# A change to a kernel

A Trainium2 kernel in raw Bass. Each change is traced through the code before it is run; then its result is given, and at the end why.

## The inputs

From the reference program:

~~~python
D_MODEL = 1024
BATCH = 1
SEQ = 256
DEPTH = 1
HEAD_DIM = 64
SB_HEADS = 8
DIL_GROUPS = ((128, 1), (512, 4), (2048, 16))
DIL_HEADS_PER_GROUP = 4
N_DIL_GROUPS = len(DIL_GROUPS)
DIL_HEADS = DIL_HEADS_PER_GROUP * N_DIL_GROUPS
SB_WIDTH = SB_HEADS * HEAD_DIM
DIL_WIDTH = DIL_HEADS * HEAD_DIM
DIL_OUT_WIDTH = DIL_HEADS_PER_GROUP * HEAD_DIM
IN_COLS = 3 * SB_WIDTH + 3 * DIL_WIDTH + 2 * D_MODEL
Q_BLOCK = 128
ROPE_THETA = 10000.0
PEER_HEADS = 8
PEER_NKEYS = 128
PEER_EXPERTS = PEER_NKEYS * PEER_NKEYS
PEER_QDIM = 256
PEER_HALF = PEER_QDIM // 2
PEER_TOPK = 16
PEER_TOKEN_CHUNK = 128
N_MOD = 6
EPS = 1e-6
PLE_DIM = 256
SGU_CHUNK = 128
SGU_GROUPS = 8
SGU_WIDTH = D_MODEL
SGU_GROUP_DIM = SGU_WIDTH // SGU_GROUPS
ATT_HEADS = 16
ATT_WIDTH = ATT_HEADS * HEAD_DIM
MOBA_BLOCK = 256
MOBA_TOPK = 3
Q_CHUNK = 64
REL_BUCKETS = 32
REL_MAX_DIST = 1024
D_FF = 4 * D_MODEL
SPLITS = (SGU_WIDTH, SGU_WIDTH, ATT_WIDTH, ATT_WIDTH, ATT_WIDTH, D_MODEL, D_MODEL)
def setup_inputs(seed=0):
    out = dict(first_inputs(seed))
    for name, value in second_inputs(seed + 1).items():
        if name != "x":
            out[name + "_2"] = value
    return out
def setup_inputs(seed=0):
    import zlib
    import numpy as np
    out = dict(_drawn_inputs(seed))
    spreads = {}
    factors = {'b_ada': 5.446,
     'g_mix': 8.0,
     'g_ffn': 6.124,
     'ln_v_g_2': 4.943,
     'ln_v_b_2': 8.0,
     'norm_ple_g_2': 26.278}
    for name, (base, spread) in spreads.items():
        noise = np.random.default_rng([zlib.crc32(name.encode()), seed]).standard_normal(out[name].shape)
        drawn = base * np.exp(spread * noise) if base else spread * noise
        out[name] = __import__('jax').numpy.asarray(drawn.astype(out[name].dtype))
    for name, factor in factors.items():
        out[name] = (out[name] * factor).astype(out[name].dtype)
    return out
~~~

## The kernel

This version passes the check below. Parts that the changes do not touch are left out, as marked.

~~~python
from contextlib import ExitStack
import numpy as np
import concourse.bass as bass
from concourse import mybir
F32 = mybir.dt.float32
U32 = mybir.dt.uint32
ALU = mybir.AluOpType
ACT = mybir.ActivationFunctionType
AX = mybir.AxisListType
P = 128
T, D = 256, 1024
TT, KC = T // P, D // P
HD = 64
SBW, DILW = 512, 768
SB_PAIRS = SBW // P
# ... lines 16 to 18 left out
NH, NK, TOPK = 8, 128, 16
NU = TT * NH
# ... lines 21 to 24 left out
EPS = 1e-6
SCALE = HD ** -0.5
GELU_A, GELU_C = 0.044715, float(np.sqrt(2.0 / np.pi))
# ... lines 28 to 35 stand in the diff
BANKS = ("M0", "M1", "SA", "S0", "S1", "T0", "T1", "OT")
VECTORS = ("c", "g_mix", "g_ffn", "g_final", "norm_mix_g_2", "norm_ffn_g_2", "norm_ple_g_2", "norm_final_g_2")
FIRST = [(s, j) for lo in (0, 2) for j in (lo, lo + 1) for s in ("sq", "sk")]
FIRST += [("sv", j) for j in range(SB_PAIRS)]
FIRST += [(s, x) for x in range(6) for s in ("dq", "dk")]
FIRST += [("dv", j) for j in range(6)]
# ... lines 42 to 67 stand in the diff
    ROW.append((by, rows[by]))
    rows[by] += 1
def late_gates(phase):
    return [(("lga", "lgb")[n % 2], n // 2) for n in range(4 * (phase + 1), 4 * (phase + 2))]
SHARED = len(FIRST)
for phase in range(-1, NH - 1):
    u = phase + 3
    if phase in (3, 4):
        what = "br1" if phase == 3 else "out1"
        FIRST += [(what, c) for c in range(3)] + [(f"q{u}", 0), (what, 3), (f"q{u}", 1)] + [(what, c) for c in range(4, KC)]
    elif phase < 3:
        FIRST += late_gates(phase)[2 if phase < 0 else 0:2] + [(f"q{u}", 0), (f"q{u}", 1)] + late_gates(phase)[2:]
    else:
        FIRST += [(f"q{u}", 0), (f"q{u}", 1)]
TURNS = 0
for n in range(LEAD + QUARTERS):
    if n >= LEAD:
        FIRST.append(("w0", n - LEAD))
    if has_turn(n):
        if TURNS // TOPK + NH + 2 < NU and TURNS % TOPK in (5, 7):
            FIRST.append((f"q{TURNS // TOPK + NH + 2}", TURNS % TOPK // 7))
        TURNS += 1
assert TURNS == NH * TOPK + 1
ALONE = len(FIRST)
FIRST += [("w1", n) for n in range(QUARTERS)]
KEPT = {("q8", half): ("q7", half) for half in (0, 1)}
SLOT, BEFORE = {}, {}
loads, held = [0] * RING, [None] * RING
order = list(range(RING))
for n, name in enumerate(FIRST):
    if n == SHARED:
        order = list(range(VR, RING))
    elif n == ALONE:
        order += list(range(VR))
    if name in KEPT:
        SLOT[name] = SLOT[KEPT[name]]
        order.append(SLOT[name][0])
        continue
    s = order.pop(0)
    if name not in KEPT.values():
        order.append(s)
    loads[s] += 1
    SLOT[name] = (s, 16 * loads[s])
    BEFORE[name] = held[s]
    held[s] = name
(X3_SQ, X3_ROOT, R3, X4_SQ, X4_ROOT, R4, R4H, LN_PART, _, LN_SUM, LN_NEG, LN_SQ, LN_ROOT, LN_INV, X5_SQ, _, X5_SUM, R5,
 X6_SQ, _, X6_SUM, X6_ROOT, R6, R6H, X7_SQ, _, _, X7_SUM, X7_ROOT, R7) = range(30)
LAST = ((("ple0", 0, 512), ("ple1", 512, 1024)), (("ple0", 0, 512), ("ple1", 512, 768), ("ple1b", 768, 1024)))
class Steps:
    def __init__(self, sem):
        self.sem, self.n, self.reg, self.per, self.at = sem, 0, None, 0, 0
    def tick(self):
        self.n += 1
        return self.sem
    def now(self):
        return self.n if self.reg is None else self.reg * self.per + self.n
    def enter(self, reg, per):
        self.reg, self.per, self.at = reg, per, self.n
# ... lines 126 to 128 left out
def build(nc, A, K, out):
    with ExitStack() as ctx:
        def sb(name, shape, dt=F32):
            return ctx.enter_context(nc.sbuf_tensor(name, shape, dt))
        def sem(name):
            return ctx.enter_context(nc.semaphore(name))
# ... lines 135 to 140 left out
        tmp = sb("tmp", [P, KC, T])
        merged = sb("merged", [P, KC, T])
# ... lines 143 to 159 left out
        def carve(*shape, dt=F32):
# ... lines 161 to 164 left out
            if dt is not F32:
# ... lines 166 to 173 left out
        qs, ks = carve(SB_PAIRS, T), carve(SB_PAIRS, T)
# ... lines 175 to 177 left out
        vd = carve(TT, DILW)
        osb, odl = carve(SB_PAIRS, T), carve(DIL_HP, T)
# ... lines 180 to 190 left out
        raw = tmp[:, 0:4, :].rearrange("p (a s) t -> p a s t", s=2)
        rope_a, rope_b = tmp[:, 4:6, :], tmp[:, 6:8, :]
        at_rows = carved[0]
        own_rows = carve(OWN, 2 * D)
        h_rows0 = carve(D)
# ... lines 196 to 217 left out
        dil_neg_max, dil_sum, dil_rcp = carve(2), carve(2), carve(2)
        sub = arena[:, at_gate:at_gate + 3 * 2 * NK].rearrange("p (a b n) -> p a b n", a=3, b=2)
        squares = tmp[:, 0:4, :].rearrange("p a t -> p (a t)").rearrange("p (c t) -> p c t", t=P)
# ... lines 221 to 226 stand in the diff
        at_attention, at_second = at_rows, at_gate + 3 * 2 * NK
        carved[0] = at_second
        x_tok = carve(TT, D)
        gt2_row = carve(D)
        rel0 = carve(AH, P)
        vec_a, vec_b = carve(D), carve(D)
        h_a, h_b = carve(KC, P), carve(KC, P)
        sgu_v, sgu_u = carve(D), carve(D)
        v_att = carve(TT, D)
# ... lines 236 to 252 left out
        z2 = merged[:, 0:2, :].rearrange("p a t -> p (a t)")
        sq2 = merged[:, 2:4, :].rearrange("p a t -> p (a t)")
        sguT = tmp[:, 0:4, :].rearrange("p a t -> p (a t)").rearrange("p (c t) -> p c t", t=P)
# ... lines 256 to 266 left out
        done = {b: sem(f"done_{b}") for b in BANKS}
        free = {b: sem(f"free_{b}") for b in BANKS}
# ... lines 269 to 271 left out
        tile_in = [sem(f"tile_in{s}") for s in range(RING)]
        vec_in, ident_in, x_in, key_in, const_in, const2_in = (
            sem(n) for n in ("vec_in", "ident_in", "x_in", "key_in", "const_in", "const2_in"))
        ada_in = [sem(f"ada_in{s}") for s in range(4)]
        ada_used, ada_ready, mod_ready = sem("ada_used"), sem("ada_ready"), sem("mod_ready")
        setup_done, silu_half, silu_ready = sem("setup_done"), sem("silu_half"), sem("silu_ready")
        sq_ready = sem("sq_ready")
        scaled, h_norm1, h_norm2 = sem("scaled"), sem("h_norm1"), sem("h_norm2")
        stick_z, stick_e, stick_ln, stick_sp, stick_d, stick_p = (
            sem(n) for n in ("stick_z", "stick_e", "stick_ln", "stick_sp", "stick_d", "stick_p"))
        roped_ready = sem("roped_ready")
# ... lines 283 to 289 stand in the diff
        tables_in, mask_in, sgu_ready = sem("tables_in"), sem("mask_in"), sem("sgu_ready")
        diag2_ready, vec_a_in, vec_b_in = sem("diag2_ready"), sem("vec_a_in"), sem("vec_b_in")
        x_sum, root_3, x_mid, root_4, r4_ready = (sem(n) for n in ("x_sum", "root_3", "x_mid", "root_4", "r4_ready"))
        gelu_sq, gelu_arg, gelu_th, gelu_done = (sem(n) for n in ("gelu_sq", "gelu_arg", "gelu_th", "gelu_done"))
        ln_mean, ln_root, v_normed = sem("ln_mean"), sem("ln_root"), sem("v_normed")
        soft_max, soft_exp, soft_inverse = sem("soft_max"), sem("soft_exp"), sem("soft_inverse")
        gate_th, gate_used, merged2 = sem("gate_th"), sem("gate_used"), sem("merged2")
        x_out2, x_ff2, root_6, r6_ready = sem("x_out2"), sem("x_ff2"), sem("root_6"), sem("r6_ready")
        ple_th, ple_used, x_ple, last_sq, r7_ready = (sem(n) for n in ("ple_th", "ple_used", "x_ple", "last_sq", "r7_ready"))
        sum_ready, root_7 = sem("sum_ready"), sem("root_7")
        o_gained, o_ready = sem("o_gained"), sem("o_ready")
        rel1_in = sem("rel1_in")
        out_done = sem("out_done")
        dve_step, act_step = sem("dve_step"), sem("act_step")
        def last_tanh(lo, hi):
            return z2 if hi <= 512 else sq2[:, lo - 512:hi - 512]
        block = ctx.enter_context(nc.Block())
        def tile_view(name):
            return A[name].rearrange("t p n -> p t n")
        w_in_v = tile_view("w_in")
        w_ada_v = A["w_ada"].rearrange("t p (c n) -> t p c n", c=KC)
# ... lines 311 to 316 left out
            bank, n = use[name]
            return free[bank], n + 1
# ... lines 319 to 329 stand in the diff
        def tile_tok(t):
            return slice(t * P, (t + 1) * P)
        @block.tensor
        def _(pe):
# ... lines 334 to 347 left out
            def tile(name):
                slot, landed = SLOT[name]
                pe.wait_ge(tile_in[slot], landed)
                return ring[:, slot]
# ... lines 352 to 359 left out
            def values(name, tt, tiles):
                bank = claim_m(name)
                for t in tiles:
                    tile(t)
                lo, n = SLOT[tiles[0]][0], len(tiles)
                for c in range(KC):
                    m = mm(bank[:, 0:n * P], hT[:, c, tile_tok(tt)], ring[:, lo:lo + n, c, :],
                           start=c == 0, stop=c == KC - 1)
                finish(m, name)
# ... lines 369 to 383 left out
            def stick_scores0():
                for j in range(SB_PAIRS):
# ... lines 386 to 422 left out
            def stick_out1(g):
                bank = claim("OT", ("stick1", g))
                r = head_rows(g)
                pe.wait_ge(*emptied(("lsv", 1)))
# ... lines 427 to 482 left out
            def dil_out1(i):
                bank = claim("OT", ("dilo1", i))
                pe.wait_ge(*emptied(("dvB", 1)))
                pe.wait_ge(*emptied(("ldvA", 1)))
# ... lines 487 to 497 left out
            def tile_gate(t, name):
                bank = claim_m(name)
                w = tile(name)
                for c in range(KC):
                    m = mm(bank[:, 0:P], w[:, c, :], hT[:, c, tile_tok(t)], start=c == 0, stop=c == KC - 1)
                finish(m, name)
# ... lines 504 to 557 left out
            def half_scores(half):
                name = ("sub", 0, half)
                bank = claim(("OT", "T0")[half], name)
                pe.wait_ge(*emptied(("q0", half)))
                finish(mm(bank[:, 0:NK], qT[:, half, :], keysT[:, half, :], start=True, stop=True), name)
            def accumulate(n):
                t, at = divmod(n, NH * TOPK)
                by, i = ROW[n]
                if by == "DVE":
                    return
                first, last = at == 0, at == NH * TOPK - 1
                if first:
                    claim("T0", ("y", t, 0))
                    claim("T1", ("y", t, 1))
                pe.wait_ge(diag_ready, i + 1)
                pe.wait_ge(*landed_rows(n))
                low = mm(twin[:, 0:512], dg[:, i % 8, :], down_row(n)[:, 0:512], start=first, stop=last)
                high = mm(twin[:, 512:1024], dg[:, i % 8, :], down_row(n)[:, 512:1024], start=first, stop=last)
                if last:
                    finish(low, ("y", t, 0))
                    finish(high, ("y", t, 1))
                    pe.wait_ge(*produced(("y", t, 1)))
                    pe.sem_inc(v_used, 1)
                else:
                    high.then_inc(v_used, 1)
# ... lines 583 to 643 left out
            values(("dvA", 0), 0, four)
            dil_turn0(0, 0)
            values(("dvB", 0), 0, two)
            rotate(5)
            dil_turn0(0, 1)
            values(("dvB", 1), 1, two)
            dil_out0(0)
            ada_columns(8)
            for c in range(KC):
                tile_gate(0, ("ga", c))
                tile_gate(0, ("gb", c))
# ... lines 655 to 678 left out
            for half in range(2):
                turn_rows(0, half, f"T{half}")
            stick_scores1(0)
# ... lines 682 to 689 stand in the diff
                    stick_sums1(0)
                elif at == (-1, 8):
                    stick_out1(0)
# ... lines 693 to 713 left out
                elif phase == 3 and k % 2 == 0:
                    branches(1, k // 2)
                elif phase == 4 and k % 2 == 0:
# ... lines 717 to 721 left out
                elif at in ((5, 13), (5, 14)):
                    turn_x(0, k - 13)
                elif at in ((6, 2), (6, 3)):
# ... lines 725 to 731 stand in the diff
                        query(phase + 3, (k - 5) // 2)
                    elif k == 10:
                        scores(phase + 3)
            for n in range(NH * TOPK):
# ... lines 736 to 743 stand in the diff
            def turn(t, name, sources):
                bank = claim(turned(t, turns[0]), name)
                turns[0] += 1
                for n, src in enumerate(sources):
# ... lines 748 to 763 left out
            def last_half(number):
                for name, lo, hi in LAST[1][1:]:
                    bank = claim_m((name, 1))
                    for q in range(4):
                        w = tile(("w1", number + q)).rearrange("p c n -> p (c n)").rearrange("p (c n) -> p c n", n=512)
                        for c in range(2):
                            m = mm(bank[:, 0:hi - lo], h_b[:, 2 * q + c, :], w[:, c, lo - 512:hi - 512],
# ... lines 771 to 816 left out
            def pieces(t, w, q):
# ... lines 818 to 850 left out
                elif at in ((26, 14), (26, 15)):
                    half = q - 14
                    pe.wait_ge(x_ff2, 2 * t + half + 1)
# ... lines 854 to 860 stand in the diff
                    for n in range(2):
                        step()
                    turn(0, ("x4", 0, 1), halves(x_tok[:, 0, :], 1))
                    step()
                number = 0
                for w, (name, count) in enumerate(GROUPS):
# ... lines 867 to 872 left out
                    for q in range(count):
# ... lines 874 to 890 left out
                        step()
                        pieces(t, w, q)
            places = iter(range(LEAD + QUARTERS))
            def gather_step():
                place = next(places)
                n = NH * TOPK + place
                if place < NH * TOPK:
                    beside(n // TOPK - 1, n % TOPK)
                if has_turn(place):
                    for r in due(n):
                        accumulate(r)
# ... lines 902 to 905 left out
        def last_use(name):
            what, n = name
            if what == "q7":
                return ("q8", n)
            if what == "sv":
                return ("sv", 0)
            if what == "lsv":
                return ("lsv", 1)
            if what == "dv":
                return ("dvA", 0) if n < 4 else ("dvB", 1)
            if what == "ldv":
                return ("ldvA", 1)
            return name
        @block.sync
        def _(eng):
            eng.dma_start(vecT[:, :], K["vecT"]).then_inc(vec_in, 16)
            eng.dma_start(xT[:, :, :].rearrange("p c t -> p (c t)"), A["x"]).then_inc(x_in, 16)
            for dst, n in ((tri, "tri"), (stick_neg, "stick_neg")):
                eng.dma_start(dst, K[n]).then_inc(const_in, 16)
            def source(name):
                what, n = name
# ... lines 927 to 942 left out
            def first_tiles(lo, hi):
                for name in FIRST[lo:hi]:
                    if name in KEPT:
                        continue
                    slot, _ = SLOT[name]
                    free_slot(name, slot)
                    src = source(name)
                    n = src.shape[1]
                    eng.dma_start(ring[:, slot].rearrange("p c n -> p (c n)")[:, 0:n], src).then_inc(tile_in[slot], 16)
            def free_slot(name, slot):
                held = BEFORE[name]
                if name[0] == "w1" and slot < VR and held[0] != "w1":
                    eng.wait_ge(v_used, rows["PE"])
                    eng.wait_ge(v_added, rows["DVE"])
                elif held is None:
                    return
                elif held[0] in ("w0", "w1") and isinstance(quarter_done[held], int):
                    eng.wait_ge(w_used, quarter_done[held])
                elif held[0] in ("w0", "w1"):
                    eng.wait_ge(*produced(quarter_done[held]))
                else:
                    eng.wait_ge(*produced(last_use(held)))
# ... lines 965 to 969 left out
            eng.dma_start(keysT[:, :, :].rearrange("p a b -> p (a b)"), A["peer_keys"]).then_inc(key_in, 16)
            first_tiles(12, FIRST.index(("q9", 0)))
# ... lines 972 to 974 left out
            eng.dma_start(sguT.rearrange("p a b -> p (a b)"), A["w_sgu_spatial_2"]).then_inc(mask_in, 16)
            eng.dma_start(pT[:, :, :].rearrange("p a b -> p (a b)"), A["p_2"]).then_inc(tables_in, 16)
            eng.dma_start(rel0.rearrange("p a b -> p (a b)"), A["rel0"]).then_inc(tables_in, 16)
            eng.dma_start(bsT, A["b_sgu_spatial_2"]).then_inc(tables_in, 16)
            eng.dma_start(vec_a, A["g_final"].partition_broadcast(P)).then_inc(vec_a_in, 16)
            eng.dma_start(vec_b, A["ln_v_g_2"].partition_broadcast(P)).then_inc(vec_b_in, 16)
            first_tiles(FIRST.index(("q9", 0)), ALONE - 12)
            for n in range(VR):
# ... lines 983 to 987 left out
            eng.dma_start(rel1.rearrange("p a b -> p (a b)"), A["rel1"]).then_inc(rel1_in, 16)
            first_tiles(ALONE + RING, len(FIRST))
# ... lines 990 to 992 left out
        def _(pool):
# ... lines 994 to 999 left out
            for ch in range(4, 12):
                if ch < 6:
                    pool.wait_ge(*produced(("ada", ch - 4)))
                else:
                    pool.wait_ge(ada_used, ch - 5)
# ... lines 1005 to 1019 stand in the diff
                    gather(u * TOPK + k)
        @block.scalar
        def _(act):
            st = Steps(act_step)
            F = nc.scalar.activation
            def copy(name, dst, width=T):
                act.wait_ge(*produced(name))
                F(dst, ps[use[name][0]][:, 0:width], ACT.Copy).then_inc(released(name), 1)
            def own():
                act.wait_ge(st.sem, st.now())
# ... lines 1030 to 1046 left out
            def stick_soft1(g):
                act.wait_ge(*emptied(("score1k0", g)))
                act.wait_ge(stick_z, 2 + g + 1)
                F(ez, zm, ACT.Abs).then_inc(st.tick(), 1)
                own()
                F(ez, ez, ACT.Exp, scale=-1.0).then_inc(st.tick(), 1)
                own()
                F(ez, ez, ACT.Ln, bias=ones[:, 0:1]).then_inc(stick_ln, 1)
# ... lines 1055 to 1069 left out
            def turned0(i, h):
                copy(("turn0", i, h), pt[:, h, 0:384], 384)
            def turned1(i, h):
                for part in range(2):
                    copy(("turn1", i, h, part), pt[:, h, 384 * part:384 * (part + 1)], 384)
# ... lines 1075 to 1091 left out
            def gate_expo(u):
                s = u % 2
                act.wait_ge(best_ready, u + 1)
                F(gate_w[:, s, :], best[:, s, :], ACT.Exp, bias=gate_n[:, s, :], accum_out=gate_s[:, s, :])\
                    .then_inc(gate_exp, 1)
# ... lines 1097 to 1100 left out
            def diagonal(n):
                u, k = divmod(n, TOPK)
                by, i = ROW[n]
                if by == "DVE":
                    return
                act.wait_ge(wgt_ready, n // 2 + 1)
                if i >= 8:
                    act.wait_ge(v_used, i - 7)
                F(dg[:, i % 8, :], ident[:, :], ACT.Copy, scale=wgt[:, u % 2, k:k + 1]).then_inc(diag_ready, 1)
            def gate_tile(t, s, c, name):
                act.wait_ge(*produced(name))
                F(gate[:, t * KC + c, s, :], ps[use[name][0]][:, 0:P], ACT.Tanh, scale=0.5).then_inc(released(name), 1)
# ... lines 1113 to 1117 left out
            for c in range(KC):
                F(tmp[:, c, :], xT[:, c, :], ACT.Square).then_inc(sq_ready, 1)
            act.wait_ge(*produced("norm1"))
            F(rt[:, :], ps["SA"][:, 0:T], ACT.Sqrt, bias=eps, scale=1.0 / D).then_inc(free["SA"], 1)
            act.wait_ge(scaled, 1)
            for c in range(KC):
                F(hT[:, c, :], tmp[:, c, :], ACT.Identity, bias=mod[0][:, c:c + 1], scale=gain[:, 0, c:c + 1])\
                    .then_inc(h_norm1, 1)
            def pair_take(j):
                copy(("sq", j), qs[:, j, :])
                copy(("sk", j), ks[:, j, :])
            def dil_raw(x):
                if x > 1:
                    act.wait_ge(roped_ready, x - 1)
                copy(("dq", x), raw[:, x % 2, 0, :])
                copy(("dk", x), raw[:, x % 2, 1, :])
# ... lines 1134 to 1139 left out
            copy(("sv", 0), vs[:, 0, :], SBW)
# ... lines 1141 to 1151 left out
            copy(("dvA", 0), vd[:, 0, 0:512], 512)
            turned0(0, 0)
            copy(("dvB", 0), vd[:, 0, 512:768])
            turned0(0, 1)
            copy(("dvB", 1), vd[:, 1, 512:768])
            dil_take(0, 0)
            for c in range(KC):
                for s, name in enumerate((("ga", c), ("gb", c))):
                    gate_tile(0, s, c, name)
# ... lines 1161 to 1176 left out
            for half in range(2):
                query_take(0, half)
                copy(("sub", 0, half), sub[:, 0, half, :], NK)
            for half in range(2):
                copy(("rows", 0, half), h_rows[0][:, half * 512:(half + 1) * 512], 512)
# ... lines 1182 to 1194 stand in the diff
                    stick_take(("stick1", 0), slice(0, HD), 1)
                    stick_old(1)
                elif at == (-1, 11):
                    stick_soft1(1)
# ... lines 1199 to 1230 left out
                elif phase == 4 and k % 2 == 1:
# ... lines 1232 to 1237 left out
                elif at in ((5, 10), (5, 12)):
                    half = (k - 10) // 2
                    copy(("rows", 1, half), h_rows[1][:, half * 512:(half + 1) * 512], 512)
                elif at in ((5, 14), (5, 15)):
                    copy(("xrows", 0, k - 14), x_tok[:, 0, (k - 14) * 512:(k - 13) * 512], 512)
                elif at in ((6, 3), (6, 4)):
                    copy(("xrows", 1, k - 3), x_tok[:, 1, (k - 3) * 512:(k - 2) * 512], 512)
                elif at == (6, 6):
                    for c in range(KC):
                        m = F(gt2_diag[:, c, :], ident[:, :], ACT.Copy, scale=mod[5][:, c:c + 1])
# ... lines 1248 to 1254 stand in the diff
                    if k in (6, 8):
                        query_take(phase + 3, (k - 6) // 2)
                    elif k == 11:
                        score_take(phase + 3)
# ... lines 1259 to 1274 stand in the diff
            def root(src, dst, signal, bias):
                F(col2[:, dst:dst + 1], col2[:, src:src + 1], ACT.Sqrt, bias=bias, scale=1.0 / D).then_inc(signal, 1)
            def gelu_take(name, t, n):
# ... lines 1278 to 1320 left out
            def taken(t, w, q):
# ... lines 1322 to 1343 left out
                elif at == (5, 1):
                    turned(("kT", t, 0), k2T[:, 0:4, tile_tok(t)])
                    act.wait_ge(v_normed, t + 1)
                    act.dma_start(vec_b, A["norm_final_g_2"].partition_broadcast(P)).then_inc(vec_b_in, 16)
                    if t == 0:
                        act.dma_start(vec_a, A["g_final"].partition_broadcast(P)).then_inc(vec_a_in, 16)
# ... lines 1350 to 1377 left out
                elif at == (15, 0):
                    copy(("plp0", t), half_of(ple, 0), 512)
                    copy(("plp1", t), half_of(ple, 1), 512)
# ... lines 1381 to 1419 left out
            def fourth_sum(t):
                act.wait_ge(x_mid, t + 1)
                act.dma_start(vec_a, A["ln_v_b_2"].partition_broadcast(P)).then_inc(vec_a_in, 16)
# ... lines 1423 to 1425 left out
            def ple_tanh(t, part):
                name, lo, hi = LAST[t][part]
                act.wait_ge(r6_ready, t + 1)
                act.wait_ge(*produced((name, t)))
                F(last_tanh(lo, hi), ps[use[(name, t)][0]][:, 0:hi - lo], ACT.Tanh, scale=col2[:, R6H:R6H + 1])\
# ... lines 1431 to 1433 left out
            def last_squares(t, part):
                _, lo, hi = LAST[t][part]
                act.wait_ge(x_ple, 2 * t + part + 1)
# ... lines 1437 to 1442 stand in the diff
                    fourth_sum(0)
                    for n in range(3):
                        step()
                act.wait_ge(r4_ready, t + 1)
                for w, (name, count) in enumerate(GROUPS):
                    for q in range(count):
                        taken(t, w, q)
                        step()
# ... lines 1451 to 1457 left out
                F(col2[:, X7_ROOT:X7_ROOT + 1], col2[:, X7_SQ + len(LAST[t]) - 1:X7_SQ + len(LAST[t])], ACT.Sqrt,
                  bias=col2[:, X7_SUM:X7_SUM + 1], scale=1.0 / D).then_inc(root_7, 1)
# ... lines 1460 to 1464 left out
                if t == 0:
                    act.wait_ge(o_ready, 1)
                    act.dma_start(out[0, tile_tok(t), 512:1024], half_of(o_tok, 1)).then_inc(out_done, 16)
                    act.dma_start(vec_b, A["ln_v_g_2"].partition_broadcast(P)).then_inc(vec_b_in, 16)
                else:
                    act.wait_ge(out_done, 4 * 16)
            places = iter(range(LEAD + QUARTERS))
            def gather_step():
                place = next(places)
                if has_turn(place):
                    gather_turn(NH * TOPK + place)
# ... lines 1476 to 1480 left out
        def _(dve):
            st = Steps(dve_step)
            V = nc.vector
            def own():
                dve.wait_ge(st.sem, st.now())
            def ada_chunk(ch):
                lo = BY_TENSOR[ch] * P
                a = ada_sum[:, ch % 3, lo:]
                slot = ada_slots[ch if ch < 4 else ch % 2]
# ... lines 1490 to 1492 left out
                for c in range(KC):
                    w = slot[:, c, lo:]
# ... lines 1495 to 1538 left out
            def stick_soft1(g):
                dve.wait_ge(stick_ln, 2 + g + 1)
                V.scalar_tensor_tensor(sp, zm, 0.0, ez, ALU.max, ALU.add).then_inc(stick_sp, 1)
# ... lines 1542 to 1653 left out
            def dot(n):
                u, k = divmod(n, TOPK)
                if n % (NH * TOPK) == 0:
                    for half in range(2):
                        dve.wait_ge(*emptied(("rows", u // NH, half)))
# ... lines 1659 to 1661 left out
            def gate_norm(u):
                s = u % 2
                dve.wait_ge(gate_exp, u + 1)
                V.reciprocal(gate_r[:, s, :], gate_s[:, s, :]).then_inc(st.tick(), 1)
                own()
                V.tensor_scalar(gate_w[:, s, :], gate_w[:, s, :], gate_r[:, s, :], 0.5, ALU.mult, ALU.mult)\
                    .then_inc(st.tick(), 1)
# ... lines 1669 to 1676 left out
            def weigh(n):
                s, ks = n // TOPK % 2, slice(n % TOPK - 1, n % TOPK + 1)
                dve.wait_ge(act_tanh, n // 2 + 1)
                own()
                V.scalar_tensor_tensor(wgt[:, s, ks], act_t[:, s, ks], 1.0, act_g[:, s, ks], ALU.add, ALU.mult)\
                    .then_inc(wgt_ready, 1)
# ... lines 1683 to 1692 left out
            V.tensor_tensor(tmp[:, :, :], xT[:, :, :], rstd[:, :].unsqueeze(1).broadcast_to([P, KC, T]), ALU.mult)\
# ... lines 1694 to 1747 left out
            ada_bias(11)
            route_half(0, 0)
            route_half(0, 1)
# ... lines 1751 to 1756 stand in the diff
                    stick_soft1(0)
                elif at == (-1, 5):
                    stick_less1(0)
                elif at == (-1, 9):
                    stick_mask1(1)
                elif at == (-1, 12):
                    stick_soft1(1)
# ... lines 1764 to 1781 left out
                elif phase == 3 and k % 2 == 1:
                    merge(1, k // 2)
                elif phase == 4 and k % 2 == 1:
# ... lines 1785 to 1791 stand in the diff
                u = phase + 2
                if u < NU:
                    if u == 1 and k == 0:
# ... lines 1795 to 1798 left out
                    elif k == 5:
                        route_best(u)
# ... lines 1801 to 1815 stand in the diff
                else:
                    add_own()
# ... lines 1818 to 1822 left out
            def add_row(n):
# ... lines 1824 to 1829 left out
                if i == 0:
                    dve.wait_ge(*produced((f"q{NH - 1}", 1)))
# ... lines 1832 to 1886 left out
            def ln_center(t):
# ... lines 1888 to 1890 left out
                V.tensor_scalar(c2(LN_NEG), c2(LN_SUM), -1.0 / D, None, ALU.mult).then_inc(st.tick(), 1)
# ... lines 1892 to 1960 left out
            def r5_squared(t):
# ... lines 1962 to 1964 left out
                V.tensor_scalar(c2(X5_SUM), c2(X5_SUM), 1.0 / D, EPS, ALU.mult, ALU.add).then_inc(st.tick(), 1)
# ... lines 1966 to 1975 left out
            def ple_add(t, part):
                _, lo, hi = LAST[t][part]
                th, xs = last_tanh(lo, hi), x_tok[:, t, lo:hi]
                dve.wait_ge(ple_th, 2 * t + part + 1)
                dve.wait_ge(*emptied((f"plp{lo // 512}", t)))
                V.scalar_tensor_tensor(th, th, 1.0, ple[:, lo:hi], ALU.add, ALU.mult).then_inc(st.tick(), 1)
                own()
                V.scalar_tensor_tensor(xs, th, 0.5, xs, ALU.mult, ALU.add).then_inc(x_ple, 1)
            def seventh_sum(t, part):
                dve.wait_ge(last_sq, 2 * t + part + 1)
                total = c2(X7_SUM)
                if part == 0:
                    V.tensor_scalar(total, c2(X7_SQ), 1.0 / D, EPS, ALU.mult, ALU.add).then_inc(sum_ready, 1)
                else:
                    dve.wait_ge(sum_ready, t + part)
                    V.scalar_tensor_tensor(total, c2(X7_SQ + part), 1.0 / D, total, ALU.mult, ALU.add).then_inc(sum_ready, 1)
# ... lines 1992 to 2050 left out
            def fourth_factor(t):
                dve.wait_ge(root_4, t + 1)
                V.reciprocal(c2(R4), c2(X4_ROOT)).then_inc(st.tick(), 1)
                own()
# ... lines 2055 to 2060 stand in the diff
                    normed(0)
                    for n in range(2):
                        step()
                    half_turned("x4", 0, 0, h_a, "norm_mix_g_2")
                    for n in range(2):
                        step()
                    half_turned("x4", 0, 1, h_a, "norm_mix_g_2")
                    fourth_factor(0)
                for w, (name, count) in enumerate(GROUPS):
                    for q in range(count):
                        added(t, w, q)
                        step()
# ... lines 2073 to 2075 left out
                for part in range(1, len(LAST[t])):
                    ple_add(t, part)
                    if part == len(LAST[t]) - 1:
                        _, lo, hi = LAST[t][part]
                        dve.wait_ge(x_ple, 2 * t + part + 1)
                        V.scalar_tensor_tensor(v_att[:, 1, lo:hi], x_tok[:, t, lo:hi], 1.0, x_tok[:, t, lo:hi], ALU.mult, ALU.mult,
# ... lines 2082 to 2087 left out
                dve.wait_ge(r7_ready, t + 1)
                dve.wait_ge(x_ple, 2 * t + len(LAST[t]))
                V.scalar_tensor_tensor(half_of(o_tok, 1), half_of(x_tok[:, t, :], 1), c2(R7), half_of(vec_b, 1),
# ... lines 2091 to 2097 stand in the diff
                if has_turn(place):
                    gather_turn(NH * TOPK + place)
            def no_step():
# ... lines 2101 to 2103 left out
def shape_constants():
    f = np.float32
    p, t = np.arange(P), np.arange(T)
    half = HD // 2
    inv = (f(10000.0) ** (-np.arange(half, dtype=f) / f(half))).astype(f)
    ang = (t.astype(f)[:, None] * inv[None, :]).astype(f)
    K = {"ident": np.eye(P, dtype=f), "tri": (p[:, None] >= p[None, :]).astype(f),
# ... lines 2111 to 2118 left out
    before = np.where(p[:, None] < p[None, :], 0, NEG)
# ... lines 2120 to 2140 left out
def lay_out(inputs):
# ... lines 2142 to 2147 left out
    x["norm_final_g_2"] = x["norm_final_g_2"].reshape(D)
    x["x"] = x["x"][0].reshape(T, KC, P).transpose(2, 1, 0).reshape(P, KC * T)
    x["peer_uv"] = np.concatenate([x.pop("peer_u")[0], x.pop("peer_v")[0]], 1)
    x["p_2"] = x["p_2"][0, 0].reshape(T, 2, P).transpose(2, 1, 0).reshape(P, 2 * T)
    x["peer_keys"] = x["peer_keys"][0].transpose(3, 0, 1, 2).reshape(P, 2 * NH * NK)
# ... lines 2153 to 2172 left out
def kernel(**inputs):
# ... lines 2174 to 2176 left out
    arrays, A, K = {}, {}, {}
    laid, vec = lay_out(inputs)
    for name, value in laid.items():
        arrays[f"in_{name}"] = np.ascontiguousarray(value)
        A[name] = nc.dram_tensor(f"in_{name}", arrays[f"in_{name}"].shape, F32, kind="ExternalInput").ap()
    constants = shape_constants()
    constants["vecT"] = vec
    for name, value in constants.items():
        arrays[f"const_{name}"] = np.ascontiguousarray(value)
        K[name] = nc.dram_tensor(f"const_{name}", value.shape, F32, kind="ExternalInput").ap()
# ... lines 2187 to 2190 left out
~~~

## The check

Each version is built for the chip and then run in the instruction-level simulator with its race detector on. The run must end, and the outputs must be finite and agree with the reference within bounds. A version can fail by a data race, a semaphore race, a deadlock, NaN or inf, wrong values, a read of memory that it has not written, or a refusal by the build. The simulator fills memory that was never written with NaN and refuses most reads of bytes that still belong to an earlier tile. The race detector takes semaphore waits and drains, with what follows from them, as order. Queue order serves between TensorE's matmuls and transposes, except in the row-tile case below; on another engine it does not order a compute instruction's write after an earlier compute instruction's read, whatever the distance. It also counts as data races, when nothing orders them, two engines on one PSUM bank and 32-partition quadrant, reads included; two matmuls from different row tiles of one tiling mode into one bank and quadrant; and two Pool instructions in which different Q7 cores both read or both write the same 16 partitions, the cores being counted from each operand's start partition. A wait on an engine's compute instruction covers its earlier compute instructions. Most reads of SBUF or PSUM bytes last written under another tensor's name are refused, padding included.

## Change 1, to the kernel above

~~~diff
--- before.py
+++ after.py
@@ -28,8 +28,9 @@
 NEG = -1e30
 LOWEST = -3.0e38
 RING = 12
-OWN, VR = 3, 8
-PAIRS = OWN + VR // 2
+OWN, LENT, VR = 3, 2, 8
+ROW_SLOTS = OWN + LENT + VR // 2
+EARLY = 63
 LAG = 2
 BY_TENSOR = (2, 2, 1, 1) + 8 * (0,)
 ARENA = 28964
@@ -42,26 +43,30 @@
 FIRST += [(s, c) for c in range(KC) for s in ("ga", "gb")]
 FIRST += [("br0", c) for c in range(KC)]
 FIRST += [("out0", c) for c in range(KC)]
-FIRST += [("lsv", j) for j in range(SB_PAIRS)] + [("q0", half) for half in (0, 1)]
-FIRST += [("ldv", j) for j in range(4)] + [("q1", half) for half in (0, 1)]
+FIRST += [("q0", half) for half in (0, 1)] + [("ldv", j) for j in range(4)]
+FIRST += [("lsv", j) for j in range(SB_PAIRS)] + [("q1", half) for half in (0, 1)]
 FIRST += [("lga", 0), ("lgb", 0)]
 GROUPS = [("v0", 4), ("v1", 4), ("bq0", 4), ("bk0", 4), ("bq1", 4), ("bk1", 4), ("va0", 4), ("va1", 4), ("u0", 4), ("u1", 4),
           ("ga0", 4), ("ga1", 4), ("gb0", 4), ("gb1", 4), ("plp", 2), ("wo0", 4), ("wo1", 4)]
 GROUPS += [(f"ff1{g}", 4) for g in range(8)] + [("ff20", 16), ("ff21", 16), ("ple0", 4), ("ple1", 4)]
 WINDOW = {name: w for w, (name, _) in enumerate(GROUPS)}
 QUARTERS = sum(n for _, n in GROUPS)
-LEAD = 6
+LEAD = 8
 def head_of(u):
     return u if u < NH else NU - 1 - u
 def has_turn(n):
     return n <= NH * TOPK
 def due(n):
-    t = max(0, n - 1) // (NH * TOPK) if n == NU * TOPK else n // (NH * TOPK)
-    lo, hi = t * NH * TOPK, (t + 1) * NH * TOPK
-    return [r for r in ((n - LAG,) if n < hi else range(hi - LAG, hi)) if r >= lo]
+    return [n - LAG] if LAG <= n < NU * TOPK else list(range(n - LAG, n)) if n == NU * TOPK else []
 def by_vector(n):
     u, k = divmod(n, TOPK)
     return u >= NH and (k % 4 == 3 if u < NU - 1 else k % 4 != 0 and k < 14)
+CYCLES = (0, 1, 2, 3, 4, 5, 7, 8, 6), (0, 1, 2, 5, 7, 8, 6)
+ROW_SLOT, landings = [], {s: [] for s in range(ROW_SLOTS)}
+for n in range(NU * TOPK):
+    s = CYCLES[0][n % 9] if n < EARLY else CYCLES[1][(n - EARLY) % 7]
+    ROW_SLOT.append((s, len(landings[s]) + 1, landings[s][-1] if landings[s] else None))
+    landings[s].append(n)
 ROW, rows = [], {"PE": 0, "DVE": 0}
 for n in range(NU * TOPK):
     by = "DVE" if by_vector(n) else "PE"
@@ -221,6 +226,7 @@
         tile_merged = merged[:, 0:4, :].rearrange("p a t -> p (a t)").rearrange("p (c t) -> p c t", t=P)
         h_rows = [h_rows0, merged[:, 4:8, :].rearrange("p a t -> p (a t)")]
         row_slots = [own_rows[:, n, :] for n in range(OWN)]
+        row_slots += [b[:, :, :].rearrange("p c t -> p (c t)") for b in (tmp, merged)]
         row_slots += [ring[:, n:n + 2, :, :].rearrange("p s c n -> p (s c n)") for n in range(0, VR, 2)]
         ada_slots = [arena[:, lo:lo + KC * 512].rearrange("p (c n) -> p c n", n=512)
                      for lo in (at_rows, at_rows + KC * 512, at_gate, at_dil)]
@@ -283,7 +289,7 @@
         dil_max, dil_exp, dil_inv, dil_p = sem("dil_max"), sem("dil_exp"), sem("dil_inv"), sem("dil_p")
         merged_tile, x_out1 = sem("merged_tile"), sem("x_out1")
         idx_ready, best_ready, gate_exp = sem("idx_ready"), sem("best_ready"), sem("gate_exp")
-        rows_in = [sem(f"rows_in{s}") for s in range(PAIRS)]
+        rows_in = [sem(f"rows_in{s}") for s in range(ROW_SLOTS)]
         dotted, v_used, v_added = sem("dotted"), sem("v_used"), sem("v_added")
         act_arg, act_tanh, wgt_ready, diag_ready = sem("act_arg"), sem("act_tanh"), sem("wgt_ready"), sem("diag_ready")
         w_used = sem("w_used")
@@ -319,11 +325,11 @@
         def released(name):
             return free[use[name][0]]
         def up_row(n):
-            return row_slots[n % PAIRS][:, 0:D]
+            return row_slots[ROW_SLOT[n][0]][:, 0:D]
         def down_row(n):
-            return row_slots[n % PAIRS][:, D:2 * D]
+            return row_slots[ROW_SLOT[n][0]][:, D:2 * D]
         def landed_rows(n):
-            return rows_in[n % PAIRS], 16 * (n // PAIRS + 1)
+            return rows_in[ROW_SLOT[n][0]], 16 * ROW_SLOT[n][1]
         def row_taken(n):
             by, i = ROW[n]
             return (v_added if by == "DVE" else v_used), i + 1
@@ -682,8 +688,10 @@
             for half in range(2):
                 query(1, half)
             scores(1)
+            values(("ldvA", 1), 1, [("ldv", j) for j in range(4)])
+            for name in late_gates(-1)[0:2]:
+                tile_gate(1, name)
             values(("lsv", 1), 1, [("lsv", j) for j in range(SB_PAIRS)])
-            values(("ldvA", 1), 1, [("ldv", j) for j in range(4)])
             def beside(phase, k):
                 at = (phase, k)
                 if at == (-1, 3):
@@ -725,7 +733,7 @@
                     turn_x(1, k - 2)
                 elif at in ((6, 8), (6, 9)):
                     spread_gt2(k - 8)
-                if phase < 3 and k in (1, 4, 9, 12):
+                if phase < 3 and k in ((9, 12) if phase < 0 else (1, 4, 9, 12)):
                     tile_gate(1, late_gates(phase)[(1, 4, 9, 12).index(k)])
                 if phase + 3 < NU:
                     if k in (5, 7):
@@ -736,8 +744,6 @@
                 beside(n // TOPK - 1, n % TOPK)
                 for r in due(n):
                     accumulate(r)
-            for r in range(NH * TOPK - LAG, NH * TOPK):
-                accumulate(r)
             def turned(t, n):
                 return "OT" if t == 0 else ("OT", "T0", "T1")[n % 3]
             turns = [0]
@@ -854,7 +860,7 @@
                     turn(t, ("x6", t, half), halves(x_tok[:, t, :], half))
             def second_block(t, step):
                 if t == 0:
-                    for n in range(3):
+                    for n in range(LAG + 3):
                         step()
                     pe.wait_ge(x_mid, 1)
                     turn(0, ("x4", 0, 0), halves(x_tok[:, 0, :], 0))
@@ -1005,15 +1011,16 @@
                 pool.dma_start(ada_slots[ch % 2], w_ada_v[ch]).then_inc(ada_in[ch % 2], 16)
             def gather(n):
                 u, k = divmod(n, TOPK)
-                if n >= PAIRS:
-                    pool.wait_ge(*row_taken(n - PAIRS))
-                elif n >= OWN:
-                    for slot in (2 * (n - OWN), 2 * (n - OWN) + 1):
+                s, _, held = ROW_SLOT[n]
+                if held is not None:
+                    pool.wait_ge(*row_taken(held))
+                elif s >= OWN + LENT:
+                    for slot in (2 * (s - OWN - LENT), 2 * (s - OWN - LENT) + 1):
                         name = [name for name in FIRST[:SHARED] if SLOT[name][0] == slot][-1]
                         pool.wait_ge(*produced(last_use(name)))
-                pool.indirect_dma_start(row_slots[n % PAIRS], None, A["peer_uv"],
+                pool.indirect_dma_start(row_slots[s], None, A["peer_uv"],
                                         bass.IndirectOffsetOnAxis(ap=expert[:, u % 3, k:k + 1], axis=0))\
-                    .then_inc(rows_in[n % PAIRS], 16)
+                    .then_inc(rows_in[s], 16)
             for u in range(NU):
                 pool.wait_ge(idx_ready, u + 1)
                 for k in range(TOPK):
@@ -1182,13 +1189,16 @@
             stick_old(0)
             for half in range(2):
                 query_take(1, half)
+            gate_expo(0)
             score_take(1)
+            stick_soft1(0)
+            copy(("ldvA", 1), vd[:, 1, 0:512], 512)
+            for s, (what, c) in enumerate(late_gates(-1)[0:2]):
+                gate_tile(1, s, c, (what, c))
             def beside(phase, k):
                 at = (phase, k)
-                if at == (-1, 1):
-                    stick_soft1(0)
+                if at == (-1, 4):
                     copy(("lsv", 1), vs[:, 1, :], SBW)
-                    copy(("ldvA", 1), vd[:, 1, 0:512], 512)
                 elif at == (-1, 6):
                     stick_prob1(0)
                 elif at == (-1, 9):
@@ -1248,7 +1258,7 @@
                     m.then_inc(diag2_ready, 1)
                 elif at in ((6, 9), (6, 10)):
                     copy(("gt2", k - 9), gt2_row[:, (k - 9) * 512:(k - 8) * 512], 512)
-                if phase < 3 and k in (2, 5, 10, 13):
+                if phase < 3 and k in ((10, 13) if phase < 0 else (2, 5, 10, 13)):
                     name = late_gates(phase)[(2, 5, 10, 13).index(k)]
                     gate_tile(1, ("lga", "lgb").index(name[0]), name[1], name)
                 if phase + 3 < NU:
@@ -1259,16 +1269,14 @@
             def gather_turn(n):
                 if n < NU * TOPK:
                     beside(n // TOPK - 1, n % TOPK)
-                    if n % TOPK == 0:
-                        gate_expo(n // TOPK)
+                    if n % TOPK == 12 and n // TOPK + 1 < NU:
+                        gate_expo(n // TOPK + 1)
                 for r in due(n):
                     diagonal(r)
                 if n % 2 == 1:
                     gelu_tanh(n)
             for n in range(NH * TOPK):
                 gather_turn(n)
-            for r in range(NH * TOPK - LAG, NH * TOPK):
-                diagonal(r)
             def square_sum(t, src, junk, at, done_after=None):
                 m = F(junk, src, ACT.Square, accum_out=col2[:, at:at + 1])
                 return m
@@ -1437,6 +1445,8 @@
                 square_sum(t, x_tok[:, t, lo:hi], v_att[:, 1, lo:hi], X7_SQ + part).then_inc(last_sq, 1)
             def second_block(t, step):
                 if t == 0:
+                    for n in range(LAG):
+                        step()
                     middle_sum(0)
                     for n in range(3):
                         step()
@@ -1751,6 +1761,7 @@
             route_best(0)
             route_index(0)
             stick_mask1(0)
+            gate_norm(0)
             def beside(phase, k):
                 at = (phase, k)
                 if at == (-1, 2):
@@ -1785,7 +1796,7 @@
                     out1_update(1, k // 2)
                 elif at == (5, 0):
                     tile_scale(1)
-                elif at == (7, 0):
+                elif at == (6, 13):
                     dve.wait_ge(mask_in, 2 * 16)
                     V.tensor_tensor(sguT, sguT, sgu_mask.unsqueeze(1).broadcast_to([P, KC, P]), ALU.mult)\
                         .then_inc(sgu_ready, 1)
@@ -1801,15 +1812,15 @@
                     elif k == 8:
                         route_index(u)
             def gather_turn(n):
-                if n % 2 == 0 and n % (NH * TOPK) > 0 or n == NU * TOPK:
+                if n % 2 == 0 and n > 0:
                     weigh(n - 1)
                 if n < NU * TOPK:
                     beside(n // TOPK - 1, n % TOPK)
                 for r in due(n):
                     add_row(r)
                 if n < NU * TOPK:
-                    if n % TOPK == 1:
-                        gate_norm(n // TOPK)
+                    if n % TOPK == 14 and n // TOPK + 1 < NU:
+                        gate_norm(n // TOPK + 1)
                     dot(n)
                     if n % 2 == 1:
                         activate(n)
@@ -2055,6 +2066,8 @@
                 V.tensor_scalar(c2(R4H), c2(R4), 0.5, None, ALU.mult).then_inc(r4_ready, 1)
             def second_block(t, step):
                 if t == 0:
+                    for n in range(LAG):
+                        step()
                     residual(0)
                     for n in range(2):
                         step()
@@ -2091,7 +2104,6 @@
                                        ALU.mult, ALU.mult).then_inc(o_ready, 1)
             for n in range(NH * TOPK):
                 gather_turn(n)
-            weigh(NH * TOPK - 1)
             places = iter(range(LEAD + QUARTERS))
             def gather_step():
                 place = next(places)
~~~

### Trace

**1. The hunks, in order.**
- Constants: `LENT = 2`, `ROW_SLOTS = 9`, `EARLY = 63`.
- `FIRST`: q0, ldv, lsv, q1, lga0, lgb0 in a new order. `LEAD` goes 6 to 8. `due` now crosses the tile border. `CYCLES` and `ROW_SLOT` give each row a slot, a landing number and a former holder.
- `row_slots` gains `tmp` and `merged`; `rows_in` grows to nine semaphores; `up_row`, `down_row` and `landed_rows` use the table.
- PE: `ldvA` and the gates lga0, lgb0 come before `lsv` and the loop; the tail accumulates go; `second_block` takes `LAG + 3` steps first.
- Pool: `gather` waits on `held` or on ring tiles.
- ACT: `gate_expo(0)`, `stick_soft1(0)`, the `ldvA` copy and two gate tiles precede the loop; the `lsv` copy moves to (-1,4); later `gate_expo` calls run at k 12; the tail diagonals go; two more steps come first.
- - DVE: `gate_norm(0)` is early and later ones run at k 14; the mask product moves to (6,13); `weigh(127)` goes into `gather_turn(128)`; two more steps come first.

**2. Ring slots.** The tiles before q0 number 8+4+12+6+16+8+8 = 62, and 62 mod 12 = 2. So q0 takes slots 2,3, ldv 4 to 7, lsv 8 to 11, q1 0,1, lga0 2 and lgb0 3, and `SHARED` = 76. `values` reads `ring[:, lo:lo + n, c, :]`; ldv and lsv are both contiguous runs of four. lga0 replaces q0, whose `last_use` is q0 itself, consumed earlier. q2 next takes slot 8, held by lsv; its load waits for `("lsv", 1)`, issued by PE before the loop. Late gates 2 and 3 are still appended in phase -1. No load waits on something behind itself.

**3. Row table.** A row is 2·1024 floats, and `tmp` and `merged` are each 8·256 = 2048 floats per partition, so shapes agree.
- Rows 0 to 8 take slots 0,1,2,3,4,5,7,8,6, all with `held` None.
- Row 9 is slot 0, held 0, landing 2, threshold 32.
- Row 57 is slot 3 and row 58 slot 4, the last uses of the lent pair.
- Row 63 is slot 0, held 54; row 66 slot 5, held 59; row 67 slot 7, held 60; row 68 slot 8, held 61; row 69 slot 6, held 62. From row 70 the distance is 7.

Row n-7 is consumed at step n-5, so Pool never waits on a later row. `rows_in` gets its next 16 only after `row_taken(held)`, which PE raises after its own landed wait, and after DVE's dot through weigh, diagonal and matmul. One gather is in flight per semaphore, so the partial-count hazard that the Trainium skill's DMA page describes does not arise.

**4. First gathers into shared ring slots.** Slot 5 is ring 0,1 (q1), slots 7 and 8 are ring 4 to 7 (ldv), slot 6 is ring 2,3 (lga0, lgb0). `FIRST[:SHARED]` gives those as last holders, and `produced(last_use(name))` waits on query(1), `ldvA` and the gates. All are issued by PE before step 0, so rows 5 to 8 cannot deadlock with the loop.

**5. First gathers into `tmp` and `merged`.** Rows 3 and 4 have no wait but `pool.wait_ge(idx_ready, u + 1)`. Is any older reader still loose? The rope views `raw`, `rope_a`, `rope_b` belong to the dilated turns. Tile 0's `tile_merged` feeds out0, and squares and normalised values lead to hT. Index 0 comes from query, `half_scores`, the sub copy and routing, each behind waits on PE or ACT, so idx_ready covers those uses transitively. `h_rows[1]` is not filled until (5,10). Whether left-out tile 1 attention or dot scratch aliases these two tensors is not printed.

**6. Handing them back.** Row 57 is last read by PE at step 59, row 58 at step 60. Tile 1's `merge(1, ...)` starts at (3,1), step 65; branch 1 is issued at step 64, after both accumulates, so a wait on its product covers them. The merge body itself is left out. `out1` and its squares start at step 80 or later. `h_rows[1]` copies at step 106 come from PSUM `rows` produced by PE still later. `sguT` is loaded on SP behind left-out lines 972 to 974, whose exact wait is not visible; any wait on tile 1's norm would cover row 57.

**7. PSUM and ACT/PE order before the loop.** PE: query(1), scores(1), ldvA, lga0, lgb0, lsv. ACT: query_take, gate_expo(0), score_take, stick_soft1(0), ldvA, the two gates, then lsv at (-1,4). With M banks alternating, lsv needs lga0 released, then query(2) at k 5 needs lgb0 and at k 7 needs lsv; every release stands before the need. `stick_out1(0)` at (-1,8) waits `emptied(("lsv", 1))`, done at ACT's k 4.

**8. A circle between gate_expo and gate_norm?** DVE issues route_best(0), route_index(0), stick_mask1(0), then gate_norm(0), which waits `gate_exp` 1. ACT's gate_expo(0) waits best_ready 1, already issued; the stick_mask1 product that ACT needs next also precedes gate_norm. No circle. Later, route_best(u+1) is at k 5 of unit u, gate_expo(u+1) at k 12, gate_norm(u+1) at k 14. ACT overwrites `gate_w` of slot (u+1)%2, last read for unit u-1 by DVE before 16u+5; best_ready u+2 covers that read.

**9. The tile border.** Step 128: weigh(127), row 126. Step 129: row 127, finishing y0. DVE then runs residual(0) after two steps. PE at step 130 claims T0 for row 128, waiting for that residual; DVE does not need row 128 to reach it. At 256 `due` gives 254 and 255, with weigh(255) just before. Steps 0 and 1 give nothing, so no row is lost or doubled. Lead counts: PE 5+2+1 = 8; ACT 2+3+3 = 8, taking the printed loops; DVE 2+2+2+2 = 8. They match `LEAD`, so `FIRST` and consumption of w0 and q stay aligned.

**10. Mask product at (6,13).** It waits `mask_in` 32. SP reaches that load after tiles before q9, the last being q7 in phase 4, so phase 6 is late enough on the visible lines. Row slots 3 and 4 have been idle since step 60.

**11. Weighing.** No printed line fails. The riskiest new access is the gather of rows 3 and 4 into `tmp` and `merged` with no slot wait of its own, closed by `pool.wait_ge(idx_ready, u + 1)` on the way in, and by PE's branch products on the way out. The remaining doubt is unseen aliasing of those two tensors, which would show as a race. The forecast is a pass.

Verdict before the run: it passes the check (chance of passing: 77 in 100).

### Result

The version passed the check. It also gave the right result on a Trainium2 chip.

## Why change 1 passed

A near version deadlocked:

~~~text
DeadlockException: Deadlock detected!
simulate(): machine quiescent with 49 timeline(s) still parked — deadlock:
  core 0 I-1007: parked on SemWait { wait: SyncWait { sync_type: semaphore, id: 118, ant_name: Some("tile_in2"), wait_mode: sem_ge_imm, wait_value: Some(112), wait_reg: None }, receive_overhead_ns: 29 }
  core 0 I-4337: parked on SemWait { wait: SyncWait { sync_type: semaphore, id: 101, ant_name: Some("done_M1"), wait_mode: sem_ge_imm, wait_value: Some(32), wait_reg: None }, receive_overhead_ns: 0 }
[cut]
~~~

From that version to this one:

~~~diff
--- before.py
+++ after.py
@@ -44,6 +44,6 @@
 FIRST += [("br0", c) for c in range(KC)]
 FIRST += [("out0", c) for c in range(KC)]
-FIRST += [("lsv", j) for j in range(SB_PAIRS)] + [("q0", half) for half in (0, 1)]
-FIRST += [("ldv", j) for j in range(4)] + [("q1", half) for half in (0, 1)]
+FIRST += [("q0", half) for half in (0, 1)] + [("ldv", j) for j in range(4)]
+FIRST += [("lsv", j) for j in range(SB_PAIRS)] + [("q1", half) for half in (0, 1)]
 FIRST += [("lga", 0), ("lgb", 0)]
 GROUPS = [("v0", 4), ("v1", 4), ("bq0", 4), ("bk0", 4), ("bq1", 4), ("bk1", 4), ("va0", 4), ("va1", 4), ("u0", 4), ("u1", 4),
~~~

The change moves PE's two gates ahead of the product that reads the lsv tiles: `for name in late_gates(-1)[0:2]: tile_gate(1, name)` now stands before `values(("lsv", 1), 1, ...)`. The easiest break is a gate's ring slot still held by lsv. The new order `[("q0", half) for half in (0, 1)]` before ldv and lsv prevents it. 62 names stand ahead and the ring has 12 slots, so q0 takes slots 2 and 3, and lga0 and lgb0 replace q0. Its products are issued earlier on PE.

The near version keeps lsv first, so lsv takes slots 2 to 5 and lga0 replaces lsv tile 0. SP's `free_slot` then waits for `("lsv", 1)`, because `last_use` returns that for lsv. PE issues lsv only after `tile(name)` for lga0. PE waits for the load and the load for PE.

The message fits: slot 2 is loaded at places 2, 14, 26, 38, 50, 62 and 74, and lga0 is place 74, the seventh load: 16·7 = 112, the printed wait on `tile_in2`. The wait on `done_M1` for 32 is likely SP's half; the message does not name the pair. The rule comes from the code. In the kernel before the change, lsv also stood first, but PE took it before the loop and the gates inside it.

The trace in hindsight. The forecast was right. Step 2 decided it: "lga0 replaces q0, whose `last_use` is q0 itself, consumed earlier". It closes exactly the circle in which the near version stopped, though it did not set out the old order's failure.

Step 10 is false in "the last being q7 in phase 4". The last tile loaded before q9 is `("out1", 7)`, appended after both halves of q7 in phase 4; the q8 entries are skipped as kept. The closing survives, since that too is phase 4. Step 3 is too narrow in "which PE raises": for the rows that DVE adds, from unit 8 on, `row_taken` gives `v_added` instead of PE's `v_used`; its conclusion stands.

Steps 5 and 6 rested on left-out lines for the earlier readers of `tmp` and `merged` and the load of `sguT`; step 7 took the alternation of the M banks unseen. The pass settles those doubts for this run, and the chip gave the right result as well.

To carry over. When a consumer is moved ahead of another on the engine that frees a shared ring, recompute which tile each slot held before, and check that the last use of that tile is issued before the moved consumer.
